# Two-layer trunk of feed-forward blocks and an attention and RWKV mixer

A Trainium2 kernel in Tile, and a series of changes to it. Each change is traced through the code, then its result is given.

`trunk` runs feed-forward and mixer blocks over 384 tokens, 128 context and 256 latent, with the 1024 channels held as eight `[P, NTOK]` tiles `ax`. `Stream.fetch` loads weights through `nc.sync` in units of eight 128 by 128 tiles, ScalarE and VectorE split each unit into `hi` and `lo`, and `mm3` accumulates three products per chunk in a PSUM bank. The mixer has two attention branches and a chunked RWKV branch with a forward and a backward scan; each branch is projected, multiplied by a sigmoid gate and summed into `ax`. Generators interleave the branches in the traced code, and `tc.issue_after` queues filler matmuls behind the RWKV ones. Pools hand out slots by tag at a tile's first write, and Tile derives every semaphore wait between engines and DMAs from the accesses to each tile.

## The inputs

The reference program's inputs, by name, type and shape:

~~~text
x_prompt: float32 [1, 128, 1024]
x_sample: float32 [1, 256, 1024]
cache_attn_k: float32 [1, 2, 128, 2, 64]
cache_attn_v: float32 [1, 2, 128, 2, 64]
cache_na_k: float32 [1, 2, 128, 8, 64]
cache_na_v: float32 [1, 2, 128, 8, 64]
state_rwkv: float32 [1, 2, 2, 8, 64, 64]
c: float32 [1, 1024]
c_ctx: float32 [1024]
w_ada: float32 [2, 1024, 9216]
b_ada: float32 [2, 9216]
ffn1_w_in: float32 [2, 1024, 5632]
ffn1_w_out: float32 [2, 2816, 1024]
ffn2_w_in: float32 [2, 1024, 5632]
ffn2_w_out: float32 [2, 2816, 1024]
w_in: float32 [2, 1024, 7296]
w_shift: float32 [2, 3, 1920]
attn_sink: float32 [2, 8]
na_rpb: float32 [2, 8, 15, 31]
decay_w0: float32 [2, 2, 512]
decay_up: float32 [2, 2, 64, 512]
iclr_a0: float32 [2, 2, 512]
iclr_up: float32 [2, 2, 64, 512]
gate_up: float32 [2, 128, 512]
k_k: float32 [2, 512]
k_a: float32 [2, 512]
r_k: float32 [2, 8, 64]
gn_g: float32 [2, 512]
gn_b: float32 [2, 512]
proj_a: float32 [2, 512, 1024]
proj_b: float32 [2, 512, 1024]
proj_c: float32 [2, 512, 1024]
w_out: float32 [2, 1024, 1024]
ln_g: float32 [2, 3, 1024]
ln_b: float32 [2, 3, 1024]
~~~

## The kernel

This version passes the check below. Parts that the changes do not touch are left out, as marked.

~~~python
from contextlib import ExitStack
from itertools import chain
import numpy as np
import concourse.bass as bass
import concourse.tile as tile
from concourse import mybir
F32 = mybir.dt.float32
F32R = mybir.dt.float32r
AF = mybir.ActivationFunctionType
ALU = mybir.AluOpType
AX = mybir.AxisListType
P = 128
D = 1024
NTOK = 384
NCTX = 128
NLAT = 256
KD = D // P
FF = 2816
NF = FF // P
DEPTH = 2
HD = 64
ALPHA = float((2 * DEPTH) ** 0.25)
LN_EPS = 1e-5
GN_EPS = 64e-5
DECAY = float(np.exp(-0.5))
UNIT = 8
RA = 0.7
CH = 64
NCH = NTOK // CH
NCC, NCL = NCTX // CH, NLAT // CH
NU = 2 * NCH
STREAMS = ((0, NCTX), (NCTX, NTOK))
GRID_W = 64
# ... lines 34 to 36 left out
C_R, C_K, C_V = C_0, C_0 + 512, C_0 + 1024
C_W, C_A, C_G = C_0 + 1536, C_0 + 1664, C_0 + 1792
G_0 = 4224
def _cols(start):
    return np.arange(start, start + P)
def _a_q_cols(m):
    return np.concatenate([np.arange(HD) + A_Q0 + HD * m, np.arange(HD) + A_Q0 + HD * (m + 4)])
C_ORDER = [C_W, C_A, C_G] + [C_K + P * i for i in range(4)] + [C_R + P * i for i in range(4)] + [C_V + P * i for i in range(4)]
CONST_COLS = {}
def _consts():
    groups = ([], [])
    def add(name, a, g=0):
        parts = groups[g]
        a = np.asarray(a, np.float32)
        full = np.zeros((P, a.shape[1]), np.float32)
        full[: a.shape[0]] = a
        CONST_COLS[name] = (sum(p.shape[1] for p in parts), a.shape[1])
        parts.append(full)
# ... lines 55 to 77 left out
    add("cos", np.tile(np.cos(ang), (4, 1)), 1)
    add("sin", np.tile(np.sin(ang), (4, 1)), 1)
# ... lines 80 to 82 left out
    add("gmask", np.tile(np.concatenate([incl, strict], 1), (2, 1)))
# ... lines 84 to 101 left out
    add("one65", np.tile(np.arange(NCH * (CH + 1)) % (CH + 1) == CH, (P, 1)))
# ... lines 103 to 107 left out
CONSTS, CONSTS_A = _consts()
VEC = {}
def _vec_layout():
    off = 0
    for name, n in (
        ("b_ada", 72), ("ln_g", 24), ("ln_b", 24), ("w_shift", 45), ("decay_w0", 8), ("iclr_a0", 8),
        ("k_k", 4), ("k_a", 4), ("r_k", 4), ("gn_g", 4), ("gn_b", 4),
    ):
        VEC[name] = (off, n)
        off += n
    return off
NVEC = _vec_layout()
WS_UNITS = DEPTH * (2 * NF * 16 + 2 * NF * 8 + 57 * 8 + 96 + 64) // UNIT
WS_SHAPE = (WS_UNITS, P, UNIT * P)
# ... lines 122 to 130 left out
    def col(v):
        return v.reshape(-1, P).T
# ... lines 133 to 160 left out
def _weights(inp, order):
    f = {k: np.asarray(inp[k]) for k in {o[0] for o in order}}
    arows = np.concatenate([_a_q_cols(m) for m in range(4)])
    n = len(order)
    assert n == WS_UNITS * UNIT
    ws = np.empty((WS_UNITS, P, UNIT, P), f["w_in"].dtype)
    for i, (name, l, k, c) in enumerate(order):
        rows = arows[P * k : P * k + P] if name == "proj_a" else np.arange(P * k, P * k + P)
        cols = _a_q_cols(c[1]) if isinstance(c, tuple) else slice(c, c + P)
        ws[i // UNIT, :, i % UNIT] = f[name][l, rows][:, cols]
    return ws.reshape(WS_SHAPE)
OUT_SHAPES = {
# ... lines 173 to 179 left out
def _unlayout(r):
    y = r["yt"].transpose(1, 0, 2).reshape(D, NTOK).T
    yp = np.ascontiguousarray(y[:NCTX])[None]
    ys = np.ascontiguousarray(y[NCTX:])[None]
    def heads(a, n):
        return np.ascontiguousarray(a.reshape(DEPTH, n, HD, P).transpose(0, 3, 1, 2))[None]
    st = r["o_st"].reshape(DEPTH, 2, HD, 4, 2, HD)
    st = np.ascontiguousarray(st.transpose(0, 4, 3, 1, 5, 2).reshape(DEPTH, 2, 8, HD, HD))[None]
    return (yp, ys, heads(r["o_ka"], 2), heads(r["o_va"], 2), heads(r["o_kb"], 8), heads(r["o_vb"], 8), st)
def trunk(tc, I, O, order, taps=None, stop=None):
    nc = tc.nc
    PS = bass.MemoryType.PSUM
    es = ExitStack()
    V, S, G, T = nc.vector, nc.scalar, nc.gpsimd, nc.tensor
    taps = taps or {}
    cpool = es.enter_context(tc.tile_pool(name="consts", bufs=1))
    lpool = es.enter_context(tc.tile_pool(name="layer", bufs=1))
    ring = es.enter_context(tc.tile_pool(name="ring", bufs=2))
    act = es.enter_context(tc.tile_pool(name="acts", bufs=1))
    psum = es.enter_context(tc.tile_pool(name="psum", bufs=1, space=PS))
    con = cpool.tile([P, CONSTS.shape[1]], F32, name="con")
    G.dma_start(out=con, in_=I["consts"])
    conA = [None]
    def C(name, rows=P):
        o, n = CONST_COLS[name]
        src = conA[0] if name in ("rot", "cos", "sin", "maska", "maskb") else con
        return src[:rows, o : o + n]
    def ps(tag, bufs, name="ps"):
        return psum.tile([P, 512], F32, tag=tag, bufs=bufs, name=name)
    def mmp(name="mm"):
        return ps("mm", 3, name)
    def atp(name="at"):
        return ps("at", 3, name)
    def rwp(name="rw"):
        return ps("rw", 2, name)
    class Stream:
        def __init__(self):
            self.unit = 0
            self.left = []
        def take(self, name, l, col, n):
            order.extend((name, l, k, col) for k in range(n))
            while len(self.left) < n:
                with tc.high_priority(offset=1500):
                    self.fetch()
            got, self.left = self.left[:n], self.left[n:]
            return got
        def fetch(self):
            raw = ring.tile([P, UNIT * P], F32, tag="raw", bufs=3, name="raw")
            nc.sync.dma_start(out=raw, in_=I["ws"][self.unit])
            self.unit += 1
            hi = ring.tile([P, UNIT * P], F32R, tag="hi", bufs=2, name="hi")
            lo = ring.tile([P, UNIT * P], F32R, tag="lo", bufs=2, name="lo")
            S.activation(out=hi, in_=raw, func=AF.Copy)
            V.tensor_tensor(out=lo, in0=raw, in1=hi.bitcast(F32), op=ALU.subtract)
            for i in range(UNIT):
                self.left.append((hi[:, i * P : (i + 1) * P], lo[:, i * P : (i + 1) * P]))
    stream = Stream()
    def mm3(out, chunks, xs):
        n = len(chunks)
        for k, ((wh, wl), (xh, xl)) in enumerate(zip(chunks, xs)):
            T.matmul(out, wh, xh, start=(k == 0), stop=False)
            T.matmul(out, wh, xl, start=False, stop=False)
            T.matmul(out, wl, xh, start=False, stop=(k == n - 1))
    def split(dst_h, dst_l, src, lo_eng):
        S.activation(out=dst_h, in_=src, func=AF.Copy)
        lo_eng.tensor_tensor(out=dst_l, in0=src, in1=dst_h.bitcast(F32), op=ALU.subtract)
    cc = cpool.tile([P, KD, 2], F32, name="cc")
    G.dma_start(out=cc, in_=I["cc"])
    cs = cpool.tile([P, KD, 32], F32, name="cs")
# ... lines 249 to 251 left out
    def load_vec(l):
        v = lpool.tile([P, NVEC], F32, tag="vec", bufs=2, name=f"vec{l}")
        G.dma_start(out=v, in_=I["vec"][l])
        vecs[l] = v
        mods[l] = lpool.tile([P, 72, 2], F32, tag="mods", bufs=2, name=f"mods{l}")
    def vcol(l, name):
        o, n = VEC[name]
        return vecs[l][:, o : o + n]
    def ada(pool, l, g):
        w = pool.tile([P, KD, 256], F32, tag="adaw", bufs=2, name="adaw")
# ... lines 262 to 266 left out
        ev = pool.tile([P, 256], F32, tag="adae", bufs=2, name="adae")
# ... lines 268 to 273 left out
    def mod(l, i, c, s):
        return mods[l][:, i * KD + c, s : s + 1]
    ax = [act.tile([P, NTOK], F32, name=f"ax{c}") for c in range(KD)]
    hh = [act.tile([P, NTOK], F32R, name=f"hh{c}") for c in range(KD)]
    hl = [act.tile([P, NTOK], F32R, name=f"hl{c}") for c in range(KD)]
    hs = list(zip(hh, hl))
    def tap(name, c, src):
        if name in taps:
            nc.sync.dma_start(out=taps[name][:, c], in_=src)
    class Norm:
        def __init__(self, pool, l, j, gate_i, half, nxt):
            self.pool, self.l, self.j, self.nxt = pool, l, j, nxt
            self.y = [None] * KD
            self.sq = None
            if half:
                g = pool.tile([P, KD, 2], F32, name="gate")
                V.tensor_scalar(out=g, in0=mods[l][:, gate_i * KD : (gate_i + 1) * KD, :], scalar1=0.5, scalar2=None, op0=ALU.mult)
                self.gate = g
            else:
                self.gate = mods[l][:, gate_i * KD : (gate_i + 1) * KD, :]
        def add(self, c, po):
            pool = self.pool
            y = ax[c]
            for s, (a, b) in enumerate(STREAMS):
                V.scalar_tensor_tensor(out=y[:, a:b], in0=po[:, a:b], scalar=self.gate[:, c, s : s + 1], in1=y[:, a:b], op0=ALU.mult, op1=ALU.add)
            self.y[c] = y
            if c == 1:
                self.sa = pool.tile([P, NTOK], F32, name="sa")
                G.tensor_tensor(out=self.sa, in0=self.y[0], in1=y, op=ALU.add)
            elif c in (2, 3):
                G.tensor_tensor(out=self.sa, in0=self.sa, in1=y, op=ALU.add)
            if c == 3:
                pm = atp("pilot")
                T.matmul(pm[:, :NTOK], C("ones"), self.sa, start=True, stop=True)
                self.mu = pool.tile([P, NTOK], F32, name="mu")
                S.activation(out=self.mu, in_=pm[:, :NTOK], func=AF.Copy, scale=1.0 / 512)
                for i in range(4):
                    self.center(i, G)
            elif c > 3:
                self.center(c, V)
        def center(self, c, eng):
# ... lines 315 to 317 left out
            sq = pool.tile([P, NTOK], F32, tag="sq", bufs=2, name="sq")
            S.activation(out=sq, in_=y, func=AF.Square)
            if c == 0:
                self.ss = pool.tile([P, NTOK], F32, name="ss")
# ... lines 322 to 328 left out
        def finish(self):
# ... lines 330 to 335 left out
            sv = pool.tile([P, 6], F32, name="sv")
            V.tensor_copy(sv, st[:, 0:6])
            dd = pool.tile([P, 3], F32, name="dd")
# ... lines 339 to 341 left out
            rs = pool.tile([P, 3], F32, name="rs")
            V.reciprocal(rs, dd)
            nd = pool.tile([P, 3], F32, name="nd")
            V.scalar_tensor_tensor(out=nd, in0=sv[:, 0:3], scalar=-1.0, in1=rs, op0=ALU.mult, op1=ALU.mult)
            dg = pool.tile([P, 2, NTOK], F32, name="dg")
# ... lines 347 to 353 left out
            if self.nxt is not None:
                nl, i0, i1 = self.nxt
                g1 = pool.tile([P, KD, 2], F32, name="g1")
                b1 = pool.tile([P, KD, 2], F32, name="b1")
# ... lines 358 to 363 left out
                ag = pool.tile([P, 2, KD], F32, name="ag")
                V.tensor_scalar(out=ag[:, 0, :], in0=lg[:, j * KD : (j + 1) * KD], scalar1=ALPHA, scalar2=None, op0=ALU.mult)
                V.tensor_scalar(out=ag[:, 1, :], in0=lb[:, j * KD : (j + 1) * KD], scalar1=ALPHA, scalar2=None, op0=ALU.mult)
            for c in range(KD):
# ... lines 368 to 370 left out
                if self.nxt is not None:
                    h = pool.tile([P, NTOK], F32, tag="h", bufs=2, name="h")
# ... lines 373 to 377 left out
                else:
                    o = pool.tile([P, NTOK], F32, tag="h", bufs=2, name="o")
                    V.tensor_scalar(out=o, in0=y, scalar1=lg[:, j * KD + c : j * KD + c + 1], scalar2=lb[:, j * KD + c : j * KD + c + 1], op0=ALU.mult, op1=ALU.add)
                    nc.sync.dma_start(out=O["yt"][:, c], in_=o)
    def ffn(l, name, j, gate_i, nxt, fill):
        with ExitStack() as st:
            pool = st.enter_context(tc.tile_pool(name=f"ffn{l}{j}", bufs=1))
            adap = st.enter_context(tc.tile_pool(name=f"ada{l}{j}", bufs=1))
            xs = []
            for i in range(NF):
# ... lines 388 to 392 left out
                si = pool.tile([P, NTOK], F32, tag="si", bufs=2, name="si")
                S.activation(out=si, in_=pa[:, :NTOK], func=AF.Silu)
                V.tensor_tensor(out=si, in0=si, in1=pg[:, :NTOK], op=ALU.mult)
                uh = pool.tile([P, NTOK], F32R, name=f"uh{i}")
                ul = pool.tile([P, NTOK], F32R, name=f"ul{i}")
                split(uh, ul, si, G)
                xs.append((uh, ul))
            while fill:
                ada(adap, *fill.pop(0))
            norm = Norm(pool, l, j, gate_i, True, nxt)
            for m in range(KD):
                po = mmp("po")
                mm3(po[:, :NTOK], stream.take(name + "_w_out", l, P * m, NF), xs)
                norm.add(m, po)
            norm.finish()
    axd = es.enter_context(tc.tile_pool(name="axd", bufs=1, space=bass.MemoryType.DRAM))
    def mixer(l, nxt):
        spill = axd.tile([P, KD, NTOK], F32, name=f"axd{l}")
        gcd = axd.tile([P, KD, NTOK], F32, name=f"gcd{l}")
        for c in range(KD):
            G.dma_start(out=spill[:, c], in_=ax[c])
        with ExitStack() as st:
            keep = st.enter_context(tc.tile_pool(name=f"keep{l}", bufs=1))
            w = {}
            oa, ob = [], []
            with tc.tile_pool(name=f"att{l}", bufs=1) as pool:
                ca = pool.tile([P, CONSTS_A.shape[1]], F32, name="ca")
# ... lines 420 to 424 left out
                for _ in conv:
                    pass
            oc = []
            with tc.tile_pool(name=f"rw{l}", bufs=1) as pool:
                fill = mixer_fill(l, keep, pool, w, ob, gcd)
                have = [0.0]
                def add(cost, until=None):
                    have[0] += cost
                    while have[0] > 0 or until is not None and until not in w:
                        with tc.issue_after(rw_last[0].ins):
                            b = next(fill, None)
                        if b is None:
                            break
                        have[0] -= b
                for cost in rwkv_gen(l, pool, keep, w, oc, add):
                    add(cost)
                add(1e9)
            for m in range(KD):
                gc = gate_tile(keep)
                G.dma_start(out=gc, in_=gcd[:, m])
                project(l, "proj_c", m, gc, oc)
        with tc.tile_pool(name=f"mo{l}", bufs=1) as pool:
            xs = []
            for c in range(KD):
                mh = pool.tile([P, NTOK], F32R, name=f"mh{c}")
                ml = pool.tile([P, NTOK], F32R, name=f"ml{c}")
                split(mh, ml, ax[c], V)
                G.dma_start(out=ax[c], in_=spill[:, c])
                xs.append((mh, ml))
            norm = Norm(pool, l, 1, 5, False, nxt)
            for m in range(KD):
                po = mmp("po")
                mm3(po[:, :NTOK], stream.take("w_out", l, P * m, KD), xs)
                norm.add(m, po)
            norm.finish()
    def gate(l, i, m, th):
        pz = mmp("pz")
        mm3(pz[:, :NTOK], stream.take("w_in", l, G_0 + D * i + P * m, KD), hs)
        S.activation(out=th, in_=pz[:, :NTOK], func=AF.Tanh, scale=0.5)
        V.tensor_scalar(out=th, in0=th, scalar1=0.5, scalar2=0.5, op0=ALU.mult, op1=ALU.add)
    def gate_tile(keep):
        return keep.tile([P, NTOK], F32, tag="gate", bufs=2, name="gt")
    def project(l, name, m, th, os):
        pp = mmp("pp")
        mm3(pp[:, :NTOK], stream.take(name, l, P * m, 4), os)
        V.tensor_tensor(out=th, in0=th, in1=pp[:, :NTOK], op=ALU.mult)
        if th is not ax[m]:
            G.tensor_tensor(out=ax[m], in0=ax[m], in1=th, op=ALU.add)
    def front_fill(l, keep, pool, w, oa):
        conv = lambda *n: [x for _ in conv_gen(l, keep, pool, w, n) for x in ()]
        for m in range(4):
            for i in (2 * m, 2 * m + 1):
                gate(l, 0, i, ax[i])
            yield
        for m in range(KD):
            project(l, "proj_a", m, ax[m], oa)
        for n in (("tw",), ("al", "k0"), ("r0", "v0")):
            conv(*n)
            yield
    def mixer_fill(l, keep, pool, w, ob, gcd):
        for m in range(KD):
            if m in (0, 2, 4):
                for n in "krv":
                    yield from conv_gen(l, keep, pool, w, [f"{n}{m // 2 + 1}"])
            elif m == 1:
                yield from conv_gen(l, keep, pool, w, ["gl"])
            th = gate_tile(keep)
            gate(l, 1, m, th)
            yield 3.9
            project(l, "proj_b", m, th, ob)
            yield 2.0
        for m in range(KD):
            th = gate_tile(keep)
            gate(l, 2, m, th)
            G.dma_start(out=gcd[:, m], in_=th)
            yield 3.9
    def softmax_t(pool, views, nk, sinks, pts):
        n = len(views)
        nm = pool.tile([P, n], F32, tag="nm", bufs=3, name="nm")
        for i, v in enumerate(views):
            V.tensor_reduce(out=nm[:, i : i + 1], in_=v, axis=AX.X, op=ALU.max)
        if sinks is not None:
            if sinks.shape[1] != n:
                sinks = sinks.to_broadcast([P, n])
            V.tensor_tensor(out=nm, in0=nm, in1=sinks, op=ALU.max)
        V.tensor_scalar(out=nm, in0=nm, scalar1=-1.0, scalar2=None, op0=ALU.mult)
        sm = pool.tile([P, n], F32, tag="sm", bufs=3, name="sm")
        pe = pool.tile([P, n, nk], F32, tag=f"pe{nk}", bufs=2, name="pe")
        for i, v in enumerate(views):
            S.activation(out=pe[:, i, :], in_=v, func=AF.Exp, bias=nm[:, i : i + 1], accum_out=sm[:, i : i + 1])
        if sinks is not None:
            V.tensor_tensor(out=nm, in0=nm, in1=sinks, op=ALU.add)
            S.activation(out=nm, in_=nm, func=AF.Exp)
            V.tensor_tensor(out=sm, in0=sm, in1=nm, op=ALU.add)
        V.reciprocal(sm, sm)
        for i in range(n):
            V.tensor_scalar(out=pe[:, i, :], in0=pe[:, i, :], scalar1=sm[:, i : i + 1], scalar2=None, op0=ALU.mult)
        for i in range(n):
            pt = rwp("pt")
            for b in range(nk // P):
                T.transpose(pt[:, b * P : (b + 1) * P], pe[:, i, b * P : (b + 1) * P], C("ident"))
            S.activation(out=pts[i], in_=pt[:, :nk].rearrange("p (b q) -> p b q", q=P), func=AF.Copy)
    def token_major(pool, src, tag):
        pt = rwp("vt")
        for b in range(3):
            T.transpose(pt[:, b * P : (b + 1) * P], src[:, b * P : (b + 1) * P], C("ident"))
        vt = pool.tile([P, 3, P], F32, tag=tag, bufs=2, name=tag)
        S.activation(out=vt, in_=pt[:, :NTOK].rearrange("p (b q) -> p b q", q=P), func=AF.Copy)
        return vt
    def half(e):
        return slice(HD * e, HD * e + HD)
    def key_stack(pool, src, e, bufs):
        kh = pool.tile([P, NTOK], F32R, tag=f"kh{e}", bufs=bufs, name="kh")
        kl = pool.tile([P, NTOK], F32R, tag=f"kl{e}", bufs=bufs, name="kl")
        a, b = half(e), half(1 - e)
        S.activation(out=kh[a], in_=src[a], func=AF.Copy)
        V.tensor_tensor(out=kl[a], in0=src[a], in1=kh[a].bitcast(F32), op=ALU.subtract)
        S.activation(out=kh[b], in_=src[a], func=AF.Copy)
        V.tensor_copy(kl[b], kl[a].bitcast(F32))
        return kh, kl
    def query_stack(pool, src, e):
        q = pool.tile([P, NLAT], F32R, tag=f"qs{e}", bufs=2, name="qs")
        a, b = half(e), half(1 - e)
        S.activation(out=q[a], in_=src[a], func=AF.Copy)
        V.tensor_tensor(out=q[b], in0=src[a], in1=q[a].bitcast(F32), op=ALU.subtract)
        return q
    def heads_pair(pool, q_ctx, q_lat, k_ctx, kst, vt, v_cache, bias, sinks, keep, name, backward=False):
        po = atp("po")
        scs = []
        for e in range(2):
            sc = atp("sc")
            T.matmul(sc[:, :P], q_ctx[half(e), :], k_ctx[half(e), :], start=True, stop=True)
            scs.append(sc[:, :P])
        ptc = pool.tile([P, 2, 1, P], F32, tag="ptc", bufs=2, name="ptc")
        softmax_t(pool, scs, P, sinks, [ptc[:, e] for e in range(2)])
        for e in range(2):
            T.matmul(po[half(e), 0:P], vt[:, 0, half(e)], ptc[:, e, 0, :], start=True, stop=True)
        for e in range(2):
            r = half(e)
            qs = query_stack(pool, q_lat, e)
            ptl = pool.tile([P, 2, 3, P], F32, tag="ptl", bufs=2, name="ptl")
            views = []
            for t in range(2):
                sl = atp("sl")
                for i in range(2):
                    T.matmul(sl[:, :NTOK], qs[:, t * P : (t + 1) * P], kst[e][i], start=(i == 0), stop=(i == 1))
                bias(sl, e, t)
                views.append(sl[:, :NTOK])
            softmax_t(pool, views, NTOK, None if sinks is None else sinks[:, e : e + 1], [ptl[:, 0], ptl[:, 1]])
            for b in range(3):
                vv = vt[:, 1 + b, r] if b < 2 else v_cache[:, r]
                T.matmul(po[r, P:NTOK], vv, ptl[:, :, b, :], start=(b == 0), stop=(b == 2))
        oh = keep.tile([P, NTOK], F32R, tag=f"{name}h", name=f"{name}h")
        ol = keep.tile([P, NTOK], F32R, tag=f"{name}l", name=f"{name}l")
        for a, b in STREAMS:
            src = po[:, a:b]
            if backward and a:
                src = src[:, ::-1]
            split(oh[:, a:b], ol[:, a:b], src, V)
        return (oh, ol)
    def rope(pool, src, dst):
        pr = rwp("rope")
        T.matmul(pr[:, :NLAT], C("rot"), src[:, NCTX:], start=True, stop=True)
        t = pool.tile([P, NLAT], F32, tag="ropet", bufs=2, name="ropet")
        V.tensor_tensor(out=t, in0=pr[:, :NLAT], in1=C("sin"), op=ALU.mult)
        G.tensor_tensor(out=dst, in0=src[:, NCTX:], in1=C("cos"), op=ALU.mult)
        V.tensor_tensor(out=dst, in0=dst, in1=t, op=ALU.add)
    def attention_gen(l, pool, keep, oa, ob):
        sink = pool.tile([P, 8], F32, name="sink")
        G.dma_start(out=sink, in_=I["sink"][l].unsqueeze(0).to_broadcast([P, 8]))
        cv = pool.tile([P, P], F32, name="cva")
        G.dma_start(out=cv, in_=I["cva"][l])
        kr = pool.tile([P, NTOK], F32, tag="kr", bufs=1, name="kr")
        G.dma_start(out=kr[:, NLAT:], in_=I["cka"][l])
        pz = mmp("pk")
        mm3(pz[:, :NTOK], stream.take("w_in", l, A_K0, KD), hs)
        kx = pool.tile([P, NTOK], F32, name="kx")
        S.activation(out=kx, in_=pz[:, :NTOK], func=AF.Copy)
        G.dma_start(out=O["o_ka"][l], in_=kx[:, :NCTX])
        pz = mmp("pv")
        mm3(pz[:, :NTOK], stream.take("w_in", l, A_V0, KD), hs)
        vx = pool.tile([P, NTOK], F32, tag="vx", bufs=1, name="vx")
        S.activation(out=vx, in_=pz[:, :NTOK], func=AF.Copy)
        G.dma_start(out=O["o_va"][l], in_=vx[:, :NCTX])
        vt = token_major(pool, vx, "vt")
        rope(pool, kx, kr[:, :NLAT])
        kst = [key_stack(pool, kr, e, 2) for e in range(2)]
        for m in range(4):
            pz = mmp("pq")
            mm3(pz[:, :NTOK], stream.take("w_in", l, ("aq", m), KD), hs)
            qx = pool.tile([P, NTOK], F32, tag="qx", bufs=2, name="qx")
            S.activation(out=qx, in_=pz[:, :NTOK], func=AF.Copy, scale=0.125)
            qr = pool.tile([P, NLAT], F32, tag="qr", bufs=2, name="qr")
            rope(pool, qx, qr)
            def bias(sl, e, t):
                a = P if t == 0 else 0
                V.tensor_tensor(out=sl[:, a : a + P], in0=sl[:, a : a + P], in1=C("maska")[:, t * P : (t + 1) * P], op=ALU.add)
            oa.append(heads_pair(pool, qx[:, :NCTX], qr, kx[:, :NCTX], kst, vt, cv, bias, sink[:, m : m + 5 : 4], keep, f"o{m}"))
            yield
        cvb = pool.tile([P, 4, P], F32, name="cvb")
        G.dma_start(out=cvb, in_=I["cvb"][l].rearrange("p (a b) -> p a b", b=P))
        for m in range(4):
            bm = pool.tile([P, 2, 2, 4, GRID_W], F32, tag="bm", bufs=1, name="bm")
            for e in range(2):
                for t in range(2):
                    for p in range(2):
                        row = 3 - (2 * t + p)
                        off = ((l * 8 + 2 * m + e) * 15 + 7 - row) * 31 + 15 - (GRID_W - 1)
                        src = bass.AP(tensor=I["rpb"].tensor, offset=off, ap=[[1, GRID_W], [31, 4], [1, GRID_W]])
                        G.dma_start(out=bm[GRID_W * p : GRID_W * (p + 1), t, e], in_=src)
            bv = bm.rearrange("p t e r c -> p (t e) (r c)")
            G.tensor_tensor(out=bv, in0=bv, in1=C("maskb").unsqueeze(1).to_broadcast([P, 4, NLAT]), op=ALU.add)
            kr = pool.tile([P, NTOK], F32, tag="kr", bufs=1, name="krb")
            G.dma_start(out=kr[:, NLAT:], in_=I["ckb"][l][:, m])
            pz = mmp("pkb")
            mm3(pz[:, :NTOK], stream.take("w_in", l, B_K0 + P * m, KD), hs)
            kc = pool.tile([P, NCTX], F32, tag="kc", bufs=2, name="kc")
            S.activation(out=kc, in_=pz[:, :NCTX], func=AF.Copy)
            S.activation(out=kr[:, :NLAT], in_=pz[:, NCTX:NTOK], func=AF.Copy)
            G.dma_start(out=O["o_kb"][l, m], in_=kc)
            kst = [key_stack(pool, kr, e, 2) for e in range(2)]
            pz = mmp("pvb")
            mm3(pz[:, :NTOK], stream.take("w_in", l, B_V0 + P * m, KD), hs)
            vx = pool.tile([P, NTOK], F32, tag="vx", bufs=1, name="vxb")
            S.activation(out=vx, in_=pz[:, :NTOK], func=AF.Copy)
            G.dma_start(out=O["o_vb"][l, m], in_=vx[:, :NCTX])
            vt = token_major(pool, vx, "vt")
            pz = mmp("pqb")
            mm3(pz[:, :NTOK], stream.take("w_in", l, B_Q0 + P * m, KD), hs)
            qx = pool.tile([P, NTOK], F32, tag="qx", bufs=2, name="qxb")
            S.activation(out=qx[:, :NCTX], in_=pz[:, :NCTX], func=AF.Copy, scale=0.125)
            S.activation(out=qx[:, NCTX:], in_=pz[:, NCTX:NTOK][:, ::-1], func=AF.Copy, scale=0.125)
            def bias(sl, e, t, bv=bv):
                V.tensor_tensor(out=sl[:, :NLAT], in0=sl[:, :NLAT], in1=bv[:, 2 * t + e, :], op=ALU.add)
            ob.append(heads_pair(pool, qx[:, :NCTX], qx[:, NCTX:], kc, kst, vt, cvb[:, m], bias, None, keep, f"o{m}", True))
            yield
    C_INDEX = {n: i for i, n in enumerate(["tw", "al", "gl"] + [f"{x}{i}" for x in "krv" for i in range(4)])}
    def conv_gen(l, keep, pool, w, names):
        wsh = vcol(l, "w_shift")
        for nm in names:
            i = C_INDEX[nm]
            pz = mmp("pc")
            mm3(pz[:, :NTOK], stream.take("w_in", l, C_ORDER[i], KD), hs)
            o = keep.tile([P, NTOK], F32, tag=("r" if nm[0] == "r" else nm), bufs=(2 if nm[0] == "r" else 1), name=nm)
            S.activation(out=o, in_=pz[:, :NTOK], func=AF.Copy, scale=wsh[:, 3 * i + 1 : 3 * i + 2])
            for a, b in STREAMS:
                V.scalar_tensor_tensor(out=o[:, a + 1 : b], in0=pz[:, a : b - 1], scalar=wsh[:, 3 * i : 3 * i + 1], in1=o[:, a + 1 : b], op0=ALU.mult, op1=ALU.add)
                V.scalar_tensor_tensor(out=o[:, a : b - 1], in0=pz[:, a + 1 : b], scalar=wsh[:, 3 * i + 2 : 3 * i + 3], in1=o[:, a : b - 1], op0=ALU.mult, op1=ALU.add)
            w[nm] = o
            if nm == "tw":
                S.activation(out=o, in_=o, func=AF.Tanh)
            elif nm == "gl":
                S.activation(out=o, in_=o, func=AF.Tanh, scale=0.5)
                V.tensor_scalar(out=o, in0=o, scalar1=0.5, scalar2=0.5, op0=ALU.mult, op1=ALU.add)
            elif nm[0] == "k":
                p = int(nm[1])
                sq = pool.tile([P, NTOK], F32, tag="th", bufs=2, name="ksq")
                S.activation(out=sq, in_=o, func=AF.Square, scale=vcol(l, "k_k")[:, p : p + 1])
                pss = rwp("kss")
                head_sums(pss, sq)
                rn = keep.tile([P, 6], F32, name=f"rn{p}")
                S.activation(out=rn, in_=pss[:, 0:6], func=AF.Sqrt)
                V.tensor_scalar(out=rn, in0=rn, scalar1=1e-12, scalar2=None, op0=ALU.max)
                V.reciprocal(rn, rn)
                w[f"rn{p}"] = rn
            elif nm == "al":
                ka = keep.tile([P, 2, 4], F32, name="ka2")
                V.tensor_scalar(out=ka[:, 0], in0=vcol(l, "k_a"), scalar1=0.5, scalar2=None, op0=ALU.mult)
                V.tensor_scalar(out=ka[:, 1], in0=vcol(l, "k_a"), scalar1=-0.5, scalar2=1.0, op0=ALU.mult, op1=ALU.add)
                w["ka"] = ka
                hb = keep.tile([P, 2, 8], F32, name="hb")
                V.tensor_scalar(out=hb[:, 0], in0=vcol(l, "decay_w0"), scalar1=0.5, scalar2=None, op0=ALU.mult)
                V.tensor_scalar(out=hb[:, 1], in0=vcol(l, "iclr_a0"), scalar1=0.5, scalar2=None, op0=ALU.mult)
                w["hb"] = hb
            yield 3.9
    def head_sums(out, sq):
        for b in range(3):
            T.matmul(out[:, 2 * b : 2 * b + 2], sq[:, b * P : (b + 1) * P], C("sel"), start=True, stop=True)
    def head_spread(pool, rn):
        rb = pool.tile([P, 3, 2, HD], F32, tag="rb", bufs=1, name="rb")
        V.tensor_copy(rb, rn.rearrange("p (b e) -> p b e", e=2).unsqueeze(3).to_broadcast([P, 3, 2, HD]))
        pe = rwp("spread")
        for b in range(3):
            rtr(pe[:, b * P : (b + 1) * P], rb[:, b].rearrange("p e f -> p (e f)"))
        return pe[:, :NTOK]
    def rev(ap, d):
        return ap[:, ::-1] if d else ap
    rw_last = [None]
    def rmm(*a, **k):
        rw_last[0] = T.matmul(*a, **k)
    def rtr(out, src):
        rw_last[0] = T.transpose(out, src, C("ident"))
    def chunk_ids(d, j):
        return (j, NCC + j) if d == 0 else (NCL + j, j)
    def idx_slice(t, d, j, both):
        a, b = chunk_ids(d, j)
        if not both:
            return t[:, b : b + 1]
        if a < b:
            return t[:, a : b + 1 : b - a]
        return t[:, a : (b - 1 if b else None) : b - a]
    def quad(d, h):
        return slice(HD * d + 32 * h, HD * d + 32 * h + 32)
    def rwkv_gen(l, pool, keep, w, oc, add):
        gt = pool.tile([P, 2 * NU + 4, 3 * CH], F32, name="gt")
        end = gt[:, 2 * NU :].rearrange("p u x -> p (u x)")
        V.memset(end, 0.0)
        V.memset(end[:, 0:256:17], 1.0)
        t16 = end[:, 0:256].rearrange("p (a b) -> p a b", b=16)
        z1 = end[:, 256 : 256 + 32 * NU].rearrange("p (u t) -> p u t", t=32)
        fix = (gt, t16, z1)
        xs = [{} for _ in range(4)]
        for cost in rwkv_prepare(l, 0, w, pool, xs[0]):
            yield 7 * cost
        for p in range(4):
            side = []
            if p:
                side.append(rwkv_scan(l, p - 1, w, pool, keep, oc, xs[p - 1]))
            if p < 3:
                side.append(rwkv_prepare(l, p + 1, w, pool, xs[p + 1]))
            side = chain(*side)
            for cost in rwkv_chunks(l, p, w, pool, fix, xs[p]):
                yield RA * cost
                add(0, f"v{min(p + 1, 3)}")
                b = next(side, None)
                if b is not None:
                    yield RA * b
            for b in side:
                yield RA * b
        for cost in rwkv_scan(l, 3, w, pool, keep, oc, xs[3]):
            yield 3 * cost
    def gd(gt, d):
        return gt[:, NU * d : NU * d + NU]
    def ec(t):
        return t.rearrange("p (e c) n -> p c e n", e=2)
    def ch(t):
        return t.rearrange("p (c t) -> p c t", t=CH)
    def rwkv_prepare(l, p, w, pool, x):
        k, r, v = (w[f"{n}{p}"] for n in ("k", "r", "v"))
        cols = slice(p * P, (p + 1) * P)
        wl = pool.tile([P, 2, P], F32, tag="wl", bufs=1, name="wl")
        G.dma_start(out=wl[:, 0], in_=I["dup_w"][l][:, cols])
        G.dma_start(out=wl[:, 1], in_=I["dup_a"][l][:, cols])
        x["st0"] = st0 = pool.tile([P, 2, HD], F32, tag="st0", bufs=2, name="st0")
        G.dma_start(out=st0, in_=I["st0"][l][:, p])
        nkk = pool.tile([P, NTOK], F32, tag="nkk", bufs=1, name="nkk")
        V.tensor_scalar(out=nkk, in0=k, scalar1=vcol(l, "k_k")[:, p : p + 1], scalar2=-1.0, op0=ALU.mult, op1=ALU.mult)
        V.tensor_tensor(out=nkk, in0=nkk, in1=head_spread(pool, w[f"rn{p}"]), op=ALU.mult)
        pws = [rwp("up") for _ in range(2)]
        for d in range(2):
            rmm(pws[d][:, :NTOK], wl[half(d), 0, :], w["tw"][half(d), :], start=True, stop=True)
        ths = []
        for d in range(2):
            th = pool.tile([P, NTOK], F32, tag="th", bufs=2, name="th")
            S.activation(out=th, in_=rev(pws[d][:, :NTOK], d), func=AF.Tanh, scale=0.5, bias=w["hb"][:, 0, 4 * d + p : 4 * d + p + 1])
            ths.append(th)
        yield 1.0
        pas = [rwp("up") for _ in range(2)]
        for d in range(2):
            rmm(pas[d][:, :NTOK], wl[half(d), 1, :], w["al"][half(d), :], start=True, stop=True)
        x["vv"] = vv = pool.tile([P, NCH, 2, CH], F32, tag="vv", bufs=1, name="vv")
        G.tensor_copy(vv[:, :, 0, :], ch(v)[:, ::-1, ::-1])
        S.activation(out=vv[:, :, 1, :], in_=ch(v), func=AF.Copy)
        x["pcs"] = pcs = pool.tile([P, 2, 2, NCL], F32, tag="pcs", bufs=2, name="pcs")
        x["arc"] = arc = pool.tile([P, 2, NCH, 2, CH], F32, tag="arc", bufs=2, name="arc")
        x["bk"] = []
        kds = []
        for d in range(2):
            ta = pool.tile([P, NTOK], F32, tag="ta", bufs=1, name="ta")
            S.activation(out=ta, in_=rev(pas[d][:, :NTOK], d), func=AF.Tanh, scale=0.5, bias=w["hb"][:, 1, 4 * d + p : 4 * d + p + 1])
            prods = []
            for nm, sc, bc in (("wq", -0.5 * DECAY, "dneg"), ("wi", 0.5 * DECAY, "dpos")):
                t = pool.tile([P, NCH, CH + 1], F32, tag=nm, bufs=1, name=nm)
                G.memset(t[:, :, CH], 0.0)
                S.activation(out=t[:, :, :CH], in_=ch(ths[d]), func=AF.Exp, scale=sc, bias=C(bc))
                f = t.rearrange("p c t -> p (c t)")[:, ::-1]
                V.tensor_tensor_scan(f, f, C("one65")[:, ::-1], 0.0, ALU.mult, ALU.add)
# ... lines 802 to 806 left out
            kd = pool.tile([P, NTOK], F32, tag="kd", bufs=2, name="kd")
            V.tensor_scalar(out=kd, in0=ta, scalar1=w["ka"][:, 0, p : p + 1], scalar2=w["ka"][:, 1, p : p + 1], op0=ALU.mult, op1=ALU.add)
            G.tensor_tensor(out=kd, in0=kd, in1=rev(k, d), op=ALU.mult)
            kds.append(kd)
            V.scalar_tensor_tensor(out=ta, in0=ta, scalar=1.0, in1=rev(nkk, d), op0=ALU.add, op1=ALU.mult)
            bk = pool.tile([P, NCH, 2, CH], F32, tag="bk", bufs=2, name="bk")
            x["bk"].append(bk)
            V.scalar_tensor_tensor(out=bk[:, :, d, :], in0=ch(ta), scalar=-0.5, in1=wq[:, :, 1:], op0=ALU.mult, op1=ALU.mult)
            G.tensor_tensor(out=bk[:, :, 1 - d, :], in0=ch(kd), in1=wq[:, :, 1:], op=ALU.mult)
            rr, nn = ch(r), ch(nkk)
            if d:
                rr, nn = rr[:, ::-1, ::-1], nn[:, ::-1, ::-1]
# ... lines 819 to 821 left out
        bo = pool.tile([P, NTOK], F32, tag="ta", bufs=1, name="bo")
        G.tensor_tensor(out=bo, in0=kds[0], in1=kds[1][:, ::-1], op=ALU.add)
        S.activation(out=r, in_=r, func=AF.Copy, scale=vcol(l, "r_k")[:, p : p + 1])
        G.tensor_tensor(out=bo, in0=bo, in1=r, op=ALU.mult)
        pb = rwp("bon")
        rmm(pb[:, :NTOK], C("blk"), bo, start=True, stop=True)
        V.tensor_tensor(out=v, in0=v, in1=pb[:, :NTOK], op=ALU.mult)
        yield 1.0
    def rwkv_chunks(l, p, w, pool, fix, x):
# ... lines 831 to 833 left out
        for d in range(2):
# ... lines 835 to 840 left out
            for c0, n in ((0, 4), (4, 2)):
# ... lines 842 to 845 left out
                for e in range(2):
                    u = NCH * e + c0
                    V.tensor_tensor(out=gd(gt, d)[:, u : u + n, HD:], in0=pg[e][:, : n * P].rearrange("p (c t) -> p c t", t=P), in1=C("gmask").unsqueeze(1).to_broadcast([P, n, P]), op=ALU.mult)
                yield 0.8
        lu = pool.tile([P, 16, 32], F32, tag="tx", bufs=2, name="lu")
# ... lines 851 to 854 left out
        l16 = pool.tile([P, 32 * NU], F32, tag="z2", bufs=1, name="l16")[:, 0:256].rearrange("p (a b) -> p a b", b=16)
        V.tensor_scalar(out=l16, in0=lu[:, :, 0:16], scalar1=C("m0"), scalar2=None, op0=ALU.mult)
        V.scalar_tensor_tensor(out=l16, in0=lu[:, :, 16:32], scalar=C("m1"), in1=l16, op0=ALU.mult, op1=ALU.add)
        pr = pool.tile([P, 225], F32, tag="pr", bufs=1, name="pr")
# ... lines 859 to 863 left out
        uvs = [pool.tile([P, NU, HD], F32, tag=f"uv{d}", bufs=1, name=f"uv{d}") for d in range(2)]
# ... lines 865 to 872 left out
        atq = pool.tile([P, NU, P], F32, tag="atq", bufs=1, name="atq")
# ... lines 874 to 886 left out
        xt = pool.tile([P, 16, CH], F32, tag="xt", bufs=1, name="xt")
        yr = pool.tile([P, 16, 32], F32, tag="yr", bufs=1, name="yr")
        for h in range(2):
            if h == 0:
                ty = pool.tile([P, 16, 32], F32, tag="tx", bufs=2, name="ty")
# ... lines 892 to 894 left out
            tx = pool.tile([P, 16, 32], F32, tag="tx", bufs=2, name="tx")
# ... lines 896 to 924 left out
        z2 = pool.tile([P, 32 * NU], F32, tag="z2", bufs=1, name="z2").rearrange("p (u t) -> p u t", t=32)
# ... lines 926 to 950 left out
        x["mt"] = mt = pool.tile([P, 2, NCH, HD], F32, tag="mt", bufs=1, name="mt")
        x["nt"] = nt = pool.tile([P, 2, NCH, HD], F32, tag="nt", bufs=1, name="nt")
        x["yt"] = yt = pool.tile([P, 2, NCH, CH], F32, tag="yt", bufs=1, name="yt")
        x["rp"] = rp = pool.tile([P, 2, NCH, CH], F32, tag="rp", bufs=1, name="rp")
# ... lines 955 to 977 left out
    def rwkv_scan(l, p, w, pool, keep, oc, x):
# ... lines 979 to 981 left out
        gu = pool.tile([P, P], F32, tag="gu", bufs=1, name="gu")
# ... lines 983 to 986 left out
        gp = pool.tile([P, NTOK], F32, tag="gp", bufs=1, name="gp")
        S.activation(out=gp, in_=pg[:, :NTOK], func=AF.Copy, scale=vcol(l, "gn_g")[:, p : p + 1])
        state = None
        for j in range(NCL):
            both = j < NCC
            lo = 0 if both and j else 1
            sp = pool.tile([P, 2, 2, HD], F32, tag="sp", bufs=2, name="sp")
# ... lines 994 to 1008 left out
            if j < NCL - 1:
                nst = pool.tile([P, 2, 2, HD], F32, tag="state", bufs=2, name="state")
# ... lines 1011 to 1025 left out
        sq = pool.tile([P, NTOK], F32, tag="th", bufs=2, name="gsq")
# ... lines 1027 to 1031 left out
        rn = pool.tile([P, 6], F32, tag="grn", bufs=1, name="grn")
# ... lines 1033 to 1036 left out
        oh = keep.tile([P, NTOK], F32R, tag=f"o{p}h", name=f"och{p}")
        ol = keep.tile([P, NTOK], F32R, tag=f"o{p}l", name=f"ocl{p}")
# ... lines 1039 to 1041 left out
    with es:
        with tc.tile_pool(name="init", bufs=1) as pool:
            load_vec(0)
            xt = []
            for c in range(KD):
                t = pool.tile([P, NTOK], F32, name=f"xt{c}")
# ... lines 1048 to 1051 left out
            for c in range(KD):
                h = pool.tile([P, NTOK], F32, tag="h0", bufs=2, name="h0")
                g1 = pool.tile([P, 2], F32, tag="g10", bufs=2, name="g10")
# ... lines 1055 to 1072 left out
def kernel(**inputs):
# ... lines 1074 to 1077 left out
    I = {n: nc.dram_tensor(n, a.shape, mybir.dt.from_np(a.dtype), kind="ExternalInput").ap() for n, a in arrays.items()}
    I["ws"] = nc.dram_tensor("ws", WS_SHAPE, F32, kind="ExternalInput").ap()
    O = {n: nc.dram_tensor(n, s, F32, kind="ExternalOutput").ap() for n, s in OUT_SHAPES.items()}
# ... lines 1081 to 1087 left out
~~~

## The check

Each version is built for the chip and then run in the instruction-level simulator with its race detector on. The run must end, and the outputs must be finite and agree with the reference within bounds. A version can fail by a data race (a PSUM bank conflict among them), a semaphore race, a deadlock, NaN or inf, wrong values, a read of memory that it has not written, or a refusal by the build. The simulator fills memory that was never written with NaN and refuses most reads of bytes that still belong to an earlier tile. Tile gives a tile its slot at its first write; tiles of one tag take their slots in the order in which the code first writes them, while other ready work may be reordered; a deadlock over slots is found when the kernel is built.

## Change 1, to the kernel above

~~~diff
--- before.py
+++ after.py
@@ -24,7 +24,6 @@
 GN_EPS = 64e-5
 DECAY = float(np.exp(-0.5))
 UNIT = 8
-RA = 0.7
 CH = 64
 NCH = NTOK // CH
 NCC, NCL = NCTX // CH, NLAT // CH
@@ -427,18 +426,17 @@
             oc = []
             with tc.tile_pool(name=f"rw{l}", bufs=1) as pool:
                 fill = mixer_fill(l, keep, pool, w, ob, gcd)
-                have = [0.0]
-                def add(cost, until=None):
-                    have[0] += cost
-                    while have[0] > 0 or until is not None and until not in w:
+                have = 0.0
+                for cost in rwkv_gen(l, pool, keep, w, oc):
+                    have += cost
+                    while have > 0:
                         with tc.issue_after(rw_last[0].ins):
                             b = next(fill, None)
                         if b is None:
                             break
-                        have[0] -= b
-                for cost in rwkv_gen(l, pool, keep, w, oc, add):
-                    add(cost)
-                add(1e9)
+                        have -= b
+                for _ in fill:
+                    pass
             for m in range(KD):
                 gc = gate_tile(keep)
                 G.dma_start(out=gc, in_=gcd[:, m])
@@ -478,21 +476,21 @@
             yield
         for m in range(KD):
             project(l, "proj_a", m, ax[m], oa)
-        for n in (("tw",), ("al", "k0"), ("r0", "v0")):
+        for n in (("tw", "al", "k0"), ("k1", "k2", "k3"), ("gl", "r0", "v0")):
             conv(*n)
             yield
     def mixer_fill(l, keep, pool, w, ob, gcd):
+        rest = ["r1", "v1", "r2", "v2", "r3", "v3"]
+        for n in rest[:2]:
+            yield from conv_gen(l, keep, pool, w, [n])
         for m in range(KD):
-            if m in (0, 2, 4):
-                for n in "krv":
-                    yield from conv_gen(l, keep, pool, w, [f"{n}{m // 2 + 1}"])
-            elif m == 1:
-                yield from conv_gen(l, keep, pool, w, ["gl"])
             th = gate_tile(keep)
             gate(l, 1, m, th)
             yield 3.9
             project(l, "proj_b", m, th, ob)
             yield 2.0
+            if m in (3, 4, 6, 7):
+                yield from conv_gen(l, keep, pool, w, [rest[{3: 2, 4: 3, 6: 4, 7: 5}[m]]])
         for m in range(KD):
             th = gate_tile(keep)
             gate(l, 2, m, th)
@@ -676,18 +674,17 @@
             elif nm == "gl":
                 S.activation(out=o, in_=o, func=AF.Tanh, scale=0.5)
                 V.tensor_scalar(out=o, in0=o, scalar1=0.5, scalar2=0.5, op0=ALU.mult, op1=ALU.add)
-            elif nm[0] == "k":
-                p = int(nm[1])
-                sq = pool.tile([P, NTOK], F32, tag="th", bufs=2, name="ksq")
-                S.activation(out=sq, in_=o, func=AF.Square, scale=vcol(l, "k_k")[:, p : p + 1])
+            elif nm == "k3":
                 pss = rwp("kss")
-                head_sums(pss, sq)
-                rn = keep.tile([P, 6], F32, name=f"rn{p}")
-                S.activation(out=rn, in_=pss[:, 0:6], func=AF.Sqrt)
+                for p in range(4):
+                    sq = pool.tile([P, NTOK], F32, tag="z", bufs=2, name="ksq")
+                    S.activation(out=sq, in_=w[f"k{p}"], func=AF.Square, scale=vcol(l, "k_k")[:, p : p + 1])
+                    head_sums(pss[:, 6 * p : 6 * p + 6], sq)
+                rn = keep.tile([P, 4, 6], F32, name="rn")
+                S.activation(out=rn, in_=pss[:, 0:24].rearrange("p (a b) -> p a b", b=6), func=AF.Sqrt)
                 V.tensor_scalar(out=rn, in0=rn, scalar1=1e-12, scalar2=None, op0=ALU.max)
                 V.reciprocal(rn, rn)
-                w[f"rn{p}"] = rn
-            elif nm == "al":
+                w["rn"] = rn
                 ka = keep.tile([P, 2, 4], F32, name="ka2")
                 V.tensor_scalar(out=ka[:, 0], in0=vcol(l, "k_a"), scalar1=0.5, scalar2=None, op0=ALU.mult)
                 V.tensor_scalar(out=ka[:, 1], in0=vcol(l, "k_a"), scalar1=-0.5, scalar2=1.0, op0=ALU.mult, op1=ALU.add)
@@ -725,7 +722,7 @@
         return t[:, a : (b - 1 if b else None) : b - a]
     def quad(d, h):
         return slice(HD * d + 32 * h, HD * d + 32 * h + 32)
-    def rwkv_gen(l, pool, keep, w, oc, add):
+    def rwkv_gen(l, pool, keep, w, oc):
         gt = pool.tile([P, 2 * NU + 4, 3 * CH], F32, name="gt")
         end = gt[:, 2 * NU :].rearrange("p u x -> p (u x)")
         V.memset(end, 0.0)
@@ -734,8 +731,7 @@
         z1 = end[:, 256 : 256 + 32 * NU].rearrange("p (u t) -> p u t", t=32)
         fix = (gt, t16, z1)
         xs = [{} for _ in range(4)]
-        for cost in rwkv_prepare(l, 0, w, pool, xs[0]):
-            yield 7 * cost
+        yield from rwkv_prepare(l, 0, w, pool, xs[0])
         for p in range(4):
             side = []
             if p:
@@ -744,15 +740,12 @@
                 side.append(rwkv_prepare(l, p + 1, w, pool, xs[p + 1]))
             side = chain(*side)
             for cost in rwkv_chunks(l, p, w, pool, fix, xs[p]):
-                yield RA * cost
-                add(0, f"v{min(p + 1, 3)}")
+                yield cost
                 b = next(side, None)
                 if b is not None:
-                    yield RA * b
-            for b in side:
-                yield RA * b
-        for cost in rwkv_scan(l, 3, w, pool, keep, oc, xs[3]):
-            yield 3 * cost
+                    yield b
+            yield from side
+        yield from rwkv_scan(l, 3, w, pool, keep, oc, xs[3])
     def gd(gt, d):
         return gt[:, NU * d : NU * d + NU]
     def ec(t):
@@ -769,7 +762,7 @@
         G.dma_start(out=st0, in_=I["st0"][l][:, p])
         nkk = pool.tile([P, NTOK], F32, tag="nkk", bufs=1, name="nkk")
         V.tensor_scalar(out=nkk, in0=k, scalar1=vcol(l, "k_k")[:, p : p + 1], scalar2=-1.0, op0=ALU.mult, op1=ALU.mult)
-        V.tensor_tensor(out=nkk, in0=nkk, in1=head_spread(pool, w[f"rn{p}"]), op=ALU.mult)
+        V.tensor_tensor(out=nkk, in0=nkk, in1=head_spread(pool, w["rn"][:, p]), op=ALU.mult)
         pws = [rwp("up") for _ in range(2)]
         for d in range(2):
             rmm(pws[d][:, :NTOK], wl[half(d), 0, :], w["tw"][half(d), :], start=True, stop=True)
@@ -819,7 +812,7 @@
             G.tensor_tensor(out=arc[:, 0, :, d, :], in0=rr, in1=wi[:, :, 1:], op=ALU.mult)
             V.tensor_tensor(out=arc[:, 1, :, d, :], in0=nn, in1=wi[:, :, :CH], op=ALU.mult)
             yield 1.0
-        bo = pool.tile([P, NTOK], F32, tag="ta", bufs=1, name="bo")
+        bo = pool.tile([P, NTOK], F32, tag="kd", bufs=2, name="bo")
         G.tensor_tensor(out=bo, in0=kds[0], in1=kds[1][:, ::-1], op=ALU.add)
         S.activation(out=r, in_=r, func=AF.Copy, scale=vcol(l, "r_k")[:, p : p + 1])
         G.tensor_tensor(out=bo, in0=bo, in1=r, op=ALU.mult)
~~~

The change computes all key norms together at `k3`, reorders the convolutions, drops the `until` rule and cost weights, and places `bo` under tag `kd`. Two things are to be checked: whether `w` holds `r` and `v` of each pair before `rwkv_prepare` looks them up, and whether `bo` can get one of the two `kd` slots at its first write, which reads `kds[0]` and `kds[1]`.

`front_fill` lists `r0`, `v0` and all four keys. `mixer_fill` begins with `r1` and `v1`, and `conv_gen` stores each in `w` before its `yield 3.9`. `rwkv_prepare` for pair 0 yields 1.0 at least four times: the first sets `have` to 1.0, pulls `r1` and leaves -2.9; the fourth brings 0.1 and pulls `v1`. Pair 1 is prepared only after the first step of `rwkv_chunks`, so its names are present. Pairs 2 and 3 are fed further down that generator, but the second place is met already in pair 0.

Tag `kd` has two slots. The loop over `d` first writes two `kd` tiles and appends them to `kds`, so both slots are held. A slot returns only after every access to its tile, and one access to each is `G.tensor_tensor(out=bo, in0=kds[0], in1=kds[1][:, ::-1], op=ALU.add)`. That add is also the first write of `bo`, the third tile on two slots. The add waits for a slot, each slot waits for its `kd` tile, and both tiles wait for the add. Nothing else can free one.

Verdict: it deadlocks.

Result: the version deadlocked.

~~~text
DeadlockException: Deadlock detected!
Tile gu_7487 (needed by I-7488, InstDMACopy from kernel.py::976) is waiting for a slot of tag 'gu' (without tag= or offset=, a tile's tag is its name) of pool 'rw0' (bufs=1); all of that tag's slots are held by gu_6558.
Tile wi_5913 (needed by I-5914, InstMemset from kernel.py::791) is waiting for a slot of tag 'wi' (without tag= or offset=, a tile's tag is its name) of pool 'rw0' (bufs=1); all of that tag's slots are held by wi_5836.
Tile hi_5998 (needed by I-6000, InstActivation from kernel.py::231) is waiting for a slot of tag 'hi' (without tag= or offset=, a tile's tag is its name) of pool 'ring' (bufs=2); all of that tag's slots are held by hi_5735, hi_5877.
[cut]
~~~

## Change 2, to the kernel above

~~~diff
--- before.py
+++ after.py
@@ -467,7 +467,7 @@
     def project(l, name, m, th, os):
         pp = mmp("pp")
         mm3(pp[:, :NTOK], stream.take(name, l, P * m, 4), os)
-        V.tensor_tensor(out=th, in0=th, in1=pp[:, :NTOK], op=ALU.mult)
+        V.scalar_tensor_tensor(out=th, in0=th, scalar=1.0, in1=pp[:, :NTOK], op0=ALU.add, op1=ALU.mult)
         if th is not ax[m]:
             G.tensor_tensor(out=ax[m], in0=ax[m], in1=th, op=ALU.add)
     def front_fill(l, keep, pool, w, oa):
@@ -496,7 +496,7 @@
         for m in range(KD):
             th = gate_tile(keep)
             gate(l, 2, m, th)
-            G.dma_start(out=gcd[:, m], in_=th)
+            nc.sync.dma_start(out=gcd[:, m], in_=th)
             yield 3.9
     def softmax_t(pool, views, nk, sinks, pts):
         n = len(views)
@@ -591,16 +591,16 @@
         V.tensor_tensor(out=dst, in0=dst, in1=t, op=ALU.add)
     def attention_gen(l, pool, keep, oa, ob):
         sink = pool.tile([P, 8], F32, name="sink")
-        G.dma_start(out=sink, in_=I["sink"][l].unsqueeze(0).to_broadcast([P, 8]))
+        nc.sync.dma_start(out=sink, in_=I["sink"][l].unsqueeze(0).to_broadcast([P, 8]))
         cv = pool.tile([P, P], F32, name="cva")
-        G.dma_start(out=cv, in_=I["cva"][l])
+        nc.sync.dma_start(out=cv, in_=I["cva"][l])
         kr = pool.tile([P, NTOK], F32, tag="kr", bufs=1, name="kr")
-        G.dma_start(out=kr[:, NLAT:], in_=I["cka"][l])
+        nc.sync.dma_start(out=kr[:, NLAT:], in_=I["cka"][l])
         pz = mmp("pk")
         mm3(pz[:, :NTOK], stream.take("w_in", l, A_K0, KD), hs)
         kx = pool.tile([P, NTOK], F32, name="kx")
         S.activation(out=kx, in_=pz[:, :NTOK], func=AF.Copy)
-        G.dma_start(out=O["o_ka"][l], in_=kx[:, :NCTX])
+        nc.sync.dma_start(out=O["o_ka"][l], in_=kx[:, :NCTX])
         pz = mmp("pv")
         mm3(pz[:, :NTOK], stream.take("w_in", l, A_V0, KD), hs)
         vx = pool.tile([P, NTOK], F32, tag="vx", bufs=1, name="vx")
~~~

The change makes `project` compute `(th + 1) * pp` in one instruction and moves the `gcd` store and several `attention_gen` transfers to the sync queue. Two things are to be checked: whether the factor `project` applies, given what `gate` leaves in `th`, is the gate of the reference, and whether each `gcd` store on the sync queue lands before `mixer` reads it back through the GpSimd queue.

`gate` ends with `S.activation(out=th, in_=pz[:, :NTOK], func=AF.Tanh, scale=0.5)` and a `V.tensor_scalar` that multiplies by 0.5 and adds 0.5. So `th` holds 0.5·tanh(z/2) + 0.5, the sigmoid of `pz`, between 0 and 1. The kernel above multiplies `pp` by exactly this and agrees with the reference. The new instruction forms `(th + 1.0) * pp`, a factor between 1 and 2; at z = 0 it is 1.5 where the reference has 0.5. The surplus is one whole `pp` per element, larger than the correct product itself. `project` serves `proj_a`, `proj_b` and `proj_c`, so all three branches are wrong in both layers.

Each `gcd[:, m]` is stored by a sync DMA from `th` and read by `G.dma_start(out=gc, in_=gcd[:, m])`. `gcd` is a tile of pool `axd`, so the read waits for the store's full completion count, which the Trainium skill (DMA: Bandwidth & Descriptors) equates with landed data. That place holds. The wrong sums still pass through `w_out` into the norm, the second layer and the final output.

Verdict: it gives wrong values.

Result: the version gave wrong values.

~~~text
output 0 (1, 128, 1024): relative error 6.075e-01 (under 2e-2 is asked for); farthest at (0, 109, 142): -2.5589327812194824 for 2.5428218841552734
output 1 (1, 256, 1024): relative error 6.103e-01 (under 2e-2 is asked for); farthest at (0, 181, 736): 3.9126899242401123 for -1.4696446657180786
output 2 (1, 2, 128, 2, 64): relative error 2.565e-01 (under 2e-2 is asked for); farthest at (0, 1, 22, 1, 18): 2.2278881072998047 for 0.3453134000301361
output 3 (1, 2, 128, 2, 64): relative error 2.675e-01 (under 2e-2 is asked for); farthest at (0, 1, 66, 0, 47): -0.544102132320404 for -2.046696662902832
output 4 (1, 2, 128, 8, 64): relative error 2.651e-01 (under 2e-2 is asked for); farthest at (0, 1, 63, 4, 9): -1.2812376022338867 for -3.1169984340667725
[cut]
~~~

## Change 3, to the kernel above

This one passes the check and is taken as given; later changes start from it.

~~~diff
--- before.py
+++ after.py
@@ -24,7 +24,6 @@
 GN_EPS = 64e-5
 DECAY = float(np.exp(-0.5))
 UNIT = 8
-RA = 0.7
 CH = 64
 NCH = NTOK // CH
 NCC, NCL = NCTX // CH, NLAT // CH
@@ -427,18 +426,17 @@
             oc = []
             with tc.tile_pool(name=f"rw{l}", bufs=1) as pool:
                 fill = mixer_fill(l, keep, pool, w, ob, gcd)
-                have = [0.0]
-                def add(cost, until=None):
-                    have[0] += cost
-                    while have[0] > 0 or until is not None and until not in w:
+                have = 0.0
+                for cost in rwkv_gen(l, pool, keep, w, oc):
+                    have += cost
+                    while have > 0:
                         with tc.issue_after(rw_last[0].ins):
                             b = next(fill, None)
                         if b is None:
                             break
-                        have[0] -= b
-                for cost in rwkv_gen(l, pool, keep, w, oc, add):
-                    add(cost)
-                add(1e9)
+                        have -= b
+                for _ in fill:
+                    pass
             for m in range(KD):
                 gc = gate_tile(keep)
                 G.dma_start(out=gc, in_=gcd[:, m])
@@ -478,21 +476,21 @@
             yield
         for m in range(KD):
             project(l, "proj_a", m, ax[m], oa)
-        for n in (("tw",), ("al", "k0"), ("r0", "v0")):
+        for n in (("tw", "al", "k0"), ("k1", "k2", "k3"), ("gl", "r0", "v0")):
             conv(*n)
             yield
     def mixer_fill(l, keep, pool, w, ob, gcd):
+        rest = ["r1", "v1", "r2", "v2", "r3", "v3"]
+        for n in rest[:2]:
+            yield from conv_gen(l, keep, pool, w, [n])
         for m in range(KD):
-            if m in (0, 2, 4):
-                for n in "krv":
-                    yield from conv_gen(l, keep, pool, w, [f"{n}{m // 2 + 1}"])
-            elif m == 1:
-                yield from conv_gen(l, keep, pool, w, ["gl"])
             th = gate_tile(keep)
             gate(l, 1, m, th)
             yield 3.9
             project(l, "proj_b", m, th, ob)
             yield 2.0
+            if m in (3, 4, 6, 7):
+                yield from conv_gen(l, keep, pool, w, [rest[{3: 2, 4: 3, 6: 4, 7: 5}[m]]])
         for m in range(KD):
             th = gate_tile(keep)
             gate(l, 2, m, th)
@@ -676,18 +674,17 @@
             elif nm == "gl":
                 S.activation(out=o, in_=o, func=AF.Tanh, scale=0.5)
                 V.tensor_scalar(out=o, in0=o, scalar1=0.5, scalar2=0.5, op0=ALU.mult, op1=ALU.add)
-            elif nm[0] == "k":
-                p = int(nm[1])
-                sq = pool.tile([P, NTOK], F32, tag="th", bufs=2, name="ksq")
-                S.activation(out=sq, in_=o, func=AF.Square, scale=vcol(l, "k_k")[:, p : p + 1])
+            elif nm == "k3":
                 pss = rwp("kss")
-                head_sums(pss, sq)
-                rn = keep.tile([P, 6], F32, name=f"rn{p}")
-                S.activation(out=rn, in_=pss[:, 0:6], func=AF.Sqrt)
+                for p in range(4):
+                    sq = pool.tile([P, NTOK], F32, tag="z", bufs=2, name="ksq")
+                    S.activation(out=sq, in_=w[f"k{p}"], func=AF.Square, scale=vcol(l, "k_k")[:, p : p + 1])
+                    head_sums(pss[:, 6 * p : 6 * p + 6], sq)
+                rn = keep.tile([P, 4, 6], F32, name="rn")
+                S.activation(out=rn, in_=pss[:, 0:24].rearrange("p (a b) -> p a b", b=6), func=AF.Sqrt)
                 V.tensor_scalar(out=rn, in0=rn, scalar1=1e-12, scalar2=None, op0=ALU.max)
                 V.reciprocal(rn, rn)
-                w[f"rn{p}"] = rn
-            elif nm == "al":
+                w["rn"] = rn
                 ka = keep.tile([P, 2, 4], F32, name="ka2")
                 V.tensor_scalar(out=ka[:, 0], in0=vcol(l, "k_a"), scalar1=0.5, scalar2=None, op0=ALU.mult)
                 V.tensor_scalar(out=ka[:, 1], in0=vcol(l, "k_a"), scalar1=-0.5, scalar2=1.0, op0=ALU.mult, op1=ALU.add)
@@ -725,7 +722,7 @@
         return t[:, a : (b - 1 if b else None) : b - a]
     def quad(d, h):
         return slice(HD * d + 32 * h, HD * d + 32 * h + 32)
-    def rwkv_gen(l, pool, keep, w, oc, add):
+    def rwkv_gen(l, pool, keep, w, oc):
         gt = pool.tile([P, 2 * NU + 4, 3 * CH], F32, name="gt")
         end = gt[:, 2 * NU :].rearrange("p u x -> p (u x)")
         V.memset(end, 0.0)
@@ -734,8 +731,7 @@
         z1 = end[:, 256 : 256 + 32 * NU].rearrange("p (u t) -> p u t", t=32)
         fix = (gt, t16, z1)
         xs = [{} for _ in range(4)]
-        for cost in rwkv_prepare(l, 0, w, pool, xs[0]):
-            yield 7 * cost
+        yield from rwkv_prepare(l, 0, w, pool, xs[0])
         for p in range(4):
             side = []
             if p:
@@ -744,15 +740,12 @@
                 side.append(rwkv_prepare(l, p + 1, w, pool, xs[p + 1]))
             side = chain(*side)
             for cost in rwkv_chunks(l, p, w, pool, fix, xs[p]):
-                yield RA * cost
-                add(0, f"v{min(p + 1, 3)}")
+                yield cost
                 b = next(side, None)
                 if b is not None:
-                    yield RA * b
-            for b in side:
-                yield RA * b
-        for cost in rwkv_scan(l, 3, w, pool, keep, oc, xs[3]):
-            yield 3 * cost
+                    yield b
+            yield from side
+        yield from rwkv_scan(l, 3, w, pool, keep, oc, xs[3])
     def gd(gt, d):
         return gt[:, NU * d : NU * d + NU]
     def ec(t):
@@ -769,7 +762,7 @@
         G.dma_start(out=st0, in_=I["st0"][l][:, p])
         nkk = pool.tile([P, NTOK], F32, tag="nkk", bufs=1, name="nkk")
         V.tensor_scalar(out=nkk, in0=k, scalar1=vcol(l, "k_k")[:, p : p + 1], scalar2=-1.0, op0=ALU.mult, op1=ALU.mult)
-        V.tensor_tensor(out=nkk, in0=nkk, in1=head_spread(pool, w[f"rn{p}"]), op=ALU.mult)
+        V.tensor_tensor(out=nkk, in0=nkk, in1=head_spread(pool, w["rn"][:, p]), op=ALU.mult)
         pws = [rwp("up") for _ in range(2)]
         for d in range(2):
             rmm(pws[d][:, :NTOK], wl[half(d), 0, :], w["tw"][half(d), :], start=True, stop=True)
~~~

## Change 4, on top of change 3

~~~diff
--- before.py
+++ after.py
@@ -758,6 +758,8 @@
         wl = pool.tile([P, 2, P], F32, tag="wl", bufs=1, name="wl")
         G.dma_start(out=wl[:, 0], in_=I["dup_w"][l][:, cols])
         G.dma_start(out=wl[:, 1], in_=I["dup_a"][l][:, cols])
+        gu = pool.tile([P, P], F32, tag="gu", bufs=1, name="gu")
+        G.dma_start(out=gu, in_=I["gup"][l][:, cols])
         x["st0"] = st0 = pool.tile([P, 2, HD], F32, tag="st0", bufs=2, name="st0")
         G.dma_start(out=st0, in_=I["st0"][l][:, p])
         nkk = pool.tile([P, NTOK], F32, tag="nkk", bufs=1, name="nkk")
@@ -812,7 +814,7 @@
             G.tensor_tensor(out=arc[:, 0, :, d, :], in0=rr, in1=wi[:, :, 1:], op=ALU.mult)
             V.tensor_tensor(out=arc[:, 1, :, d, :], in0=nn, in1=wi[:, :, :CH], op=ALU.mult)
             yield 1.0
-        bo = pool.tile([P, NTOK], F32, tag="ta", bufs=1, name="bo")
+        bo = pool.tile([P, NTOK], F32, tag="kd", bufs=2, name="bo")
         G.tensor_tensor(out=bo, in0=kds[0], in1=kds[1][:, ::-1], op=ALU.add)
         S.activation(out=r, in_=r, func=AF.Copy, scale=vcol(l, "r_k")[:, p : p + 1])
         G.tensor_tensor(out=bo, in0=bo, in1=r, op=ALU.mult)
~~~

The change adds a `gu` tile and its load to `rwkv_prepare` and allocates `bo` under tag `kd` with two buffers instead of `ta`. Two things are to be checked: whether the `gu` that `rwkv_scan` multiplies by holds its own pair's columns given the single `gu` slot, and whether a `kd` slot is free for `bo` at its first write, which reads `kds[0]` and `kds[1]`.

`gu` in `rwkv_prepare` is a local name: the printed lines load it from `I["gup"][l][:, cols]` and do not put it in `x`. `rwkv_scan` still makes its own tile with `gu = pool.tile([P, P], F32, tag="gu", bufs=1, name="gu")`, so what it multiplies by is not the new tile. Both share one slot, but the new tile's only printed access is its load, after which the slot returns. The added load is idle traffic and closes no circle.

In `rwkv_prepare`, the loop over `d` creates `kd` twice under `tag="kd", bufs=2` and appends both to `kds`, so after `d = 1` two slots of two are held. Each tile is read for `bk` and once more by `G.tensor_tensor(out=bo, in0=kds[0], in1=kds[1][:, ::-1], op=ALU.add)`. `bo` now takes its slot from `kd` at its first write, which is this add. The add needs a third slot; a slot opens only when `kds[0]` or `kds[1]` has had its last access; that access is the add. With two held and none free, pair 0 already stops here, and the build finds the deadlock.

Verdict: it deadlocks.

Result: the version deadlocked.

~~~text
DeadlockException: Deadlock detected!
Tile gu_6923 (needed by I-6924, InstDMACopy from kernel.py::762) is waiting for a slot of tag 'gu' (without tag= or offset=, a tile's tag is its name) of pool 'rw0' (bufs=1); all of that tag's slots are held by gu_6562.
Tile wi_5917 (needed by I-5918, InstMemset from kernel.py::793) is waiting for a slot of tag 'wi' (without tag= or offset=, a tile's tag is its name) of pool 'rw0' (bufs=1); all of that tag's slots are held by wi_5840.
Tile hi_6002 (needed by I-6004, InstActivation from kernel.py::231) is waiting for a slot of tag 'hi' (without tag= or offset=, a tile's tag is its name) of pool 'ring' (bufs=2); all of that tag's slots are held by hi_5737, hi_5881.
[cut]
~~~
